# A change to a kernel

A Trainium2 kernel in raw Bass. Each change is traced through the code before it is run; then its result is given, and at the end why.

## The inputs

From the reference program:

~~~python
D_MODEL = 1024
BATCH = 1
SEQ = 256
DEPTH = 1
DEC_BATCH = 1
DEC_SEQ = 64
PAST_LEN = 512
CHUNK = 64
HEAD_DIM = 64
MIX_DIM = D_MODEL
ATT_DIM = MIX_DIM // 2
N_HEADS = ATT_DIM // HEAD_DIM
N_KV_HEADS = max(1, N_HEADS // 4)
Q_PER_KV = N_HEADS // N_KV_HEADS
KV_DIM = N_KV_HEADS * HEAD_DIM
CONV_DIM = MIX_DIM - ATT_DIM
CONV_W = 3
WINDOW = 128
WIN_CHUNKS = WINDOW // CHUNK
IN_DIM = ATT_DIM + 2 * KV_DIM + 3 * CONV_DIM
SPLITS = (ATT_DIM, ATT_DIM + KV_DIM, ATT_DIM + 2 * KV_DIM,
          ATT_DIM + 2 * KV_DIM + CONV_DIM, ATT_DIM + 2 * KV_DIM + 2 * CONV_DIM)
N_EXPERTS = 32
TOP_K = 4
D_FF = D_MODEL
SWIGLU_LIMIT = 7.0
SWIGLU_ALPHA = 1.702
ROW_BLOCK = 128
EPS = 1e-6
NEG = -1e30
kernel_name = 'hybrid_swa_sink_shortconv_moe_stream_step'
_drawn_inputs = setup_inputs
def setup_inputs(seed: int = 0) -> dict:
    key = jax.random.key(seed)
    ks = jax.random.split(key, 19)
    win_cache = min(WINDOW, PAST_LEN)
    def nrm(k, shape, scale=1.0):
        return jax.random.normal(k, shape, jnp.float32) * scale
    return {
        'x_prompt': nrm(ks[0], (BATCH, SEQ, D_MODEL)),
        'x_sample': nrm(ks[1], (DEC_BATCH, DEC_SEQ, D_MODEL)),
        'cache_k': nrm(ks[2], (DEPTH, DEC_BATCH, win_cache, N_KV_HEADS, HEAD_DIM)),
        'cache_v': nrm(ks[3], (DEPTH, DEC_BATCH, win_cache, N_KV_HEADS, HEAD_DIM)),
        'state_conv': nrm(ks[4], (DEPTH, DEC_BATCH, CONV_W - 1, CONV_DIM)),
        'norm1_g': 1.0 + nrm(ks[5], (DEPTH, D_MODEL), 0.1),
        'w_in': nrm(ks[6], (DEPTH, D_MODEL, IN_DIM), D_MODEL ** -0.5),
        'q_norm_g': 1.0 + nrm(ks[7], (DEPTH, HEAD_DIM), 0.1),
        'k_norm_g': 1.0 + nrm(ks[8], (DEPTH, HEAD_DIM), 0.1),
        'sinks': nrm(ks[9], (DEPTH, N_HEADS), 1.0),
        'conv_w': nrm(ks[10], (DEPTH, CONV_W, CONV_DIM), CONV_W ** -0.5),
        'w_out': nrm(ks[11], (DEPTH, MIX_DIM, D_MODEL), MIX_DIM ** -0.5),
        'norm2_g': 1.0 + nrm(ks[12], (DEPTH, D_MODEL), 0.1),
        'w_router': nrm(ks[13], (DEPTH, D_MODEL, N_EXPERTS), D_MODEL ** -0.5),
        'b_router': nrm(ks[14], (DEPTH, N_EXPERTS), 0.01),
        'w_gu': nrm(ks[15], (DEPTH, N_EXPERTS, D_MODEL, 2 * D_FF), D_MODEL ** -0.5),
        'b_gu': nrm(ks[16], (DEPTH, N_EXPERTS, 2 * D_FF), 0.01),
        'w_down': nrm(ks[17], (DEPTH, N_EXPERTS, D_FF, D_MODEL), D_FF ** -0.5),
        'b_down': nrm(ks[18], (DEPTH, N_EXPERTS, D_MODEL), 0.01),
    }
def setup_inputs(seed=0):
    import zlib
    import numpy as np
    out = dict(_drawn_inputs(seed))
    spreads = {}
    factors = {'q_norm_g': 2.719, 'sinks': 8.0, 'b_gu': 8.0, 'b_down': 8.0}
    for name, (base, spread) in spreads.items():
        noise = np.random.default_rng([zlib.crc32(name.encode()), seed]).standard_normal(out[name].shape)
        drawn = base * np.exp(spread * noise) if base else spread * noise
        out[name] = __import__('jax').numpy.asarray(drawn.astype(out[name].dtype))
    for name, factor in factors.items():
        out[name] = (out[name] * factor).astype(out[name].dtype)
    return out
~~~

## The kernel

This version passes the check below. Parts that the changes do not touch are left out, as marked.

~~~python
from contextlib import ExitStack
import concourse.bass as bass
from concourse import mybir
ALU = mybir.AluOpType
ACT = mybir.ActivationFunctionType
AX = mybir.AxisListType
F32 = mybir.dt.float32
F32R = mybir.dt.float32r
I32 = mybir.dt.int32
P = 128
CHUNK = 64
HEAD_DIM = 64
TOP_K = 4
# ... lines 14 to 16 left out
CAP = 64
NO_LOGIT = 3.0e38
def hybrid_layer_kernel(nc, x_prompt, x_sample, cache_k, cache_v, state_conv, norm1_g, w_in, q_norm_g,
# ... lines 20 to 22 left out
    SEQ, D = x_prompt.shape[1:]
    DEC = x_sample.shape[1]
# ... lines 25 to 27 left out
    KV = NKV * HEAD_DIM
    ATT = NH * HEAD_DIM
    CONV = conv_w.shape[2]
    CW = conv_w.shape[1]
    WIN = cache_k.shape[2]
    NE = w_router.shape[2]
    FF = w_down.shape[2]
    KT = D // P
    FT = FF // P
    CT = CONV // P
    TOK = SEQ + DEC
    NT = 3
    TT = [(0, P), (P, P), (2 * P, DEC)]
    HALF = D // 2
    QT = ATT // P
    NCH = TOK // CHUNK
    SAMPLE = NCH - 1
    MIX = (ATT + CONV) // P
# ... lines 46 to 49 left out
    GUC, DNC = KT, FT * D // FLAT
    CH = GUC + DNC
    FPC = FLAT // D
# ... lines 53 to 57 left out
    with ctx:
        def sb(name, shape, dt=F32):
            return ctx.enter_context(nc.sbuf_tensor(name, shape, dt))
        class Region:
# ... lines 62 to 66 left out
            def put(self, name, *shape, dt=F32, at=None, rows=P):
                size = 4
                for d in shape:
                    size *= d
                at = self.at if at is None else at
                assert at % 32 == 0 and at + size <= self.size, (self.name, name, at + size)
                self.at = at + -(-size // 32) * 32
                return nc.alloc_sbuf_tensor_at(name, [rows, *shape], dt, offset=self.base + at)
        def sem(name):
            return ctx.enter_context(nc.semaphore(name))
# ... lines 77 to 83 stand in the diff
        ring = ring_region.put("ring", RING, FLAT)
        FREE_SLOTS = 2
        w_qkv = ring_region.put("w_qkv", KT, QKV, at=FREE_SLOTS * SLOT)
        QKV_SLOTS = ring_region.at // SLOT
        w_chc = ring_region.put("w_chc", KT, 2 * CONV)
        w_b = ring_region.put("w_b", KT, CONV)
        BCH_SLOTS = ring_region.at // SLOT
        w_o = ring_region.put("w_o", MIX, D)
        mixT = ring_region.put("mixT", MIX, TOK)
        uT = ring_region.put("uT", CT, UW)
        bias_rows = ring_region.put("bias_rows", 2 * FF, rows=NE, at=15 * SLOT)
        work_region = Region("work_region", 39936)
# ... lines 96 to 101 left out
        oh = work_region.put("oh", NT, 2, CAP)
# ... lines 103 to 108 left out
        ohT_last = work_region.put("ohT_last", NT * P, dt=F32R, at=32768)
        v_nat = work_region.put("v_nat", NT, KV, at=0)
        k_out = work_region.put("k_out", 2, KV)
        ck_nat = work_region.put("ck_nat", KV)
        cv_nat = work_region.put("cv_nat", KV)
        vec_rows = work_region.put("vec_rows", P, rows=NV)
# ... lines 115 to 128 stand in the diff
        before = sb("before", [P, P])
        head_ones = sb("head_ones", [P, P])
# ... lines 131 to 136 stand in the diff
        b_guT = sb("b_guT", [P, 2 * FT, NE])
        x = sb("x", [P, NT, D])
        hn = sb("hn", [P, NT, D])
        ckT = sb("ckT", [P, P])
# ... lines 141 to 143 left out
        u_out = probsT[0:CW - 1, :, :]
        smx = sb("smx", [P, 8, 4])
        st = sb("st", [P, 4, NT])
        lg = sb("lg", [P, NT, NE])
        top8 = sb("top8", [P, NT, 8])
        top4 = sb("top4", [P, NT, 8])
        left = sb("left", [P, NT, NE])
        sel = sb("sel", [P, NT, NE])
        neg_top = sb("neg_top", [P, NT])
        gates = sb("gates", [P, NT, NE])
        gsum = sb("gsum", [P, NT])
        rank = sb("rank", [P, NT, NE])
        counts = sb("counts", [P, NE], I32)
        most = sb("most", [P, 1])
        most_i = sb("most_i", [P, 1], I32)
# ... lines 159 to 161 left out
        first_marked = sem("first_marked")
        b_down_in, sink_in, router_in = sem("b_down_in"), sem("sink_in"), sem("router_in")
        vec_in, bias_in, ck_in, cv_in = (sem(n) for n in ("vec_in", "bias_in", "ck_in", "cv_in"))
        chunk_in = [sem(f"chunk_in{q}") for q in range(RING)]
        chunk_used = sem("chunk_used")
        kv_stored = sem("kv_stored")
        y_stored = sem("y_stored")
        zeroed, consts, eps_set, heads_set = sem("zeroed"), sem("consts"), sem("eps_set"), sem("heads_set")
        router_set, conv_pad = sem("router_set"), sem("conv_pad")
        x_sumsq, x_std, x_rstd, x_scaled = (sem(n) for n in ("x_sumsq", "x_std", "x_rstd", "x_scaled"))
        vec_turned, vec_ready = sem("vec_turned"), sem("vec_ready")
        bias_turned, bias_ready = sem("bias_turned"), sem("bias_ready")
        x_turned, xnT_ready = sem("x_turned"), sem("xnT_ready")
# ... lines 175 to 180 stand in the diff
            "sink_set", "scores_done", "smx_step", "smx_neg", "exp_done", "probs_ready"))
        probs_turned, probsT_ready, att_done, att_mixed = (sem(n) for n in (
            "probs_turned", "probsT_ready", "att_done", "att_mixed"))
        k_turned, k_out_ready, u_turned, u_out_ready = (sem(n) for n in (
# ... lines 185 to 191 stand in the diff
        rows_moved, round_set = sem("rows_moved"), sem("round_set")
        gates_turned, gatesT_ready = sem("gates_turned"), sem("gatesT_ready")
        oh_ready, ohg_step, ohg_ready, oh_turned, gate_ready, ohT_ready = (sem(n) for n in (
            "oh_ready", "ohg_step", "ohg_ready", "oh_turned", "gate_ready", "ohT_ready"))
        gathered, xT_front, xT_back = sem("gathered"), sem("xT_front"), sem("xT_back")
        hn_padded = sem("hn_padded")
        g_copied, u_copied, gu_turned = sem("g_copied"), sem("u_copied"), sem("gu_turned")
        g_biased, g_ready, u_biased, u_clipped, sig_ready, gs_ready, he_ready = (sem(n) for n in (
            "g_biased", "g_ready", "u_biased", "u_clipped", "sig_ready", "gs_ready", "he_ready"))
        yh_ready, yl_ready = sem("yh_ready"), sem("yl_ready")
        scattered, last_but_one, added, y_ready = (sem(n) for n in ("scattered", "last_but_one", "added", "y_ready"))
# ... lines 203 to 207 left out
        BCH_BANK = [3, 4, 5]
        SC = ps[:, 6:8, :].rearrange("p a (b k) -> p (a b) k", b=2)
# ... lines 210 to 219 stand in the diff
                return ps[:, 0:2, :].rearrange("p a (k t) -> p (a k) t", t=n)
            return ps[:, 3, :].rearrange("p (k t) -> p k t", t=n)
        def gu_banks(j):
            return ps[:, 0:4, :] if j == 0 else ps[:, 4:8, :]
        def by_feature(banks):
            return banks.rearrange("p a n -> p (a n)").rearrange("p (a f c) -> p a f c", a=2, c=2 * CAP)
        def gathered_banks(j):
            first = (0, 4)[j] if j < 2 else 2
            return ps[:, first:first + 2, :].rearrange("p a n -> p (a n)").rearrange("p (k c) -> p k c", c=2 * CAP)
        Y = ps[:, 2:4, :]
        OT = ps[:, 1, :]
        GT = ps[0:NE, 7, 0:NT * P]
        Y_LAST = ps[:, 4:6, :]
# ... lines 233 to 242 left out
        NTH = {ec: n for n, ec in enumerate(ORDER)}
# ... lines 244 to 251 left out
        def key_window(c):
            if c == SAMPLE:
                return 0, WIN + DEC
            first = max(0, c - WIN // CHUNK)
            return (first % 2) * CHUNK, (c + 1 - first) * CHUNK
        def features(part, f):
            m, a = f // FPC, f % FPC
            first = part * FF + m * FPC * P + a
# ... lines 260 to 281 left out
        def _(sp):
            def load(e, c, slot, arrived):
                src = gu_dram[e, c] if c < GUC else dn_dram[e, c - GUC]
# ... lines 285 to 289 left out
            sp.wait_ge(sink_in, 16)
            sp.dma_start(w_chc[:, :, :], in_dram[:, :, QKV + CONV:IN_DIM]).then_inc(wch_in, 16)
            sp.dma_start(w_b[:, :, :], in_dram[:, :, QKV:QKV + CONV]).then_inc(wb_in, 16)
# ... lines 293 to 296 left out
            sp.dma_start(w_o[:, QT:MIX, :],
                         w_out[0, ATT:ATT + CONV, :].rearrange("(j p) n -> p j n", p=P)).then_inc(wo_in, 16)
            for n, (e, c) in enumerate(ORDER):
                if n == FREE_SLOTS:
# ... lines 301 to 308 stand in the diff
            def store_y(told, base, times):
                for t, (_, n) in enumerate(TT):
                    sp.wait_ge(told, base + 2 * (t + 1))
                    dst = y_prompt[0, t * P:(t + 1) * P, :] if t < 2 else y_sample[0]
                    sp.dma_start(dst, x[0:n, t, :]).then_inc(y_stored, 16)
                sp.wait_ge(y_stored, 16 * NT * times)
            store_y(added, 2 * NT * (PAIRS - 2), 1)
            def again(n, e):
                sp.wait_ge(chunk_used, n * CH + ALL - CH)
# ... lines 318 to 324 stand in the diff
            pool.memset(ones[:, :], 1.0).then_inc(zeroed, 1)
            pool.wait_ge(zeroed, 2)
            pool.affine_select(out=ident[:, :], in_=ident[:, :], compare_op=ALU.not_equal, fill=1.0,
# ... lines 328 to 334 stand in the diff
            pool.memset(hn[DEC:P, NT - 1, :], 0.0).then_inc(hn_padded, 1)
            roll = WIN - DEC
            rows_of = lambda a: a[0, 0].rearrange("t h d -> t (h d)")
            pool.wait_ge(ck_in, 16)
            pool.dma_start(rows_of(new_k_sample)[0:roll, :], ck_nat[DEC:WIN, :]).then_inc(kv_stored, 16)
            pool.wait_ge(cv_in, 16)
            pool.dma_start(rows_of(new_v_sample)[0:roll, :], cv_nat[DEC:WIN, :]).then_inc(kv_stored, 16)
            pool.wait_ge(v_ready, 2)
            pool.dma_start(rows_of(new_v_prompt), v_nat[:, 1, :]).then_inc(kv_stored, 16)
            pool.dma_start(rows_of(new_v_sample)[roll:WIN, :], v_nat[0:DEC, 2, :]).then_inc(kv_stored, 16)
            pool.wait_ge(k_out_ready, 2)
            pool.dma_start(rows_of(new_k_prompt), k_out[:, 0, :]).then_inc(kv_stored, 16)
            pool.dma_start(rows_of(new_k_sample)[roll:WIN, :], k_out[0:DEC, 1, :]).then_inc(kv_stored, 16)
            pool.wait_ge(bch_done, 3 * CT)
# ... lines 349 to 359 stand in the diff
            pe.wait_ge(consts, 3)
            for t, (_, n) in enumerate(TT):
                pe.wait_ge(x_scaled, t + 1)
                per = KT // len(XT_BANK[t])
                for k in range(KT):
                    out = ps[:, XT_BANK[t][k // per], (k % per) * n:(k % per + 1) * n]
# ... lines 366 to 372 stand in the diff
            def turn_biases():
                pe.wait_ge(bias_in, 16)
                for f in range(2 * FT):
                    last = nc.tensor.transpose(ps[:, 6, f * NE:(f + 1) * NE], bias_rows[:, features(f // FT, f % FT)],
                                               ident[0:NE, 0:NE])
                last.then_inc(bias_turned, 1)
            pe.wait_ge(xnT_ready, len(TT) + 2)
# ... lines 380 to 390 left out
            for i in range(1 + QT):
                if i == 2:
                    pe.wait_ge(vec_ready, 2)
                for k in range(KT):
                    cols = w_qkv[:, k, ATT:ATT + KV] if i == 0 else w_qkv[:, k, (i - 1) * P:i * P]
# ... lines 396 to 442 left out
            def attend(c):
# ... lines 444 to 450 left out
                for b in range(4):
                    g, jp = b // 2, b % 2
                    cols = slice(g * HEAD_DIM, (g + 1) * HEAD_DIM)
# ... lines 454 to 465 left out
            for n in range(3 * CT):
# ... lines 467 to 485 left out
                if n % 2 == 0:
                    if n // 2 >= 1:
                        turn_probs(n // 2 - 1)
                    if n // 2 < NCH:
                        scores(n // 2)
                elif n >= 3:
# ... lines 492 to 538 stand in the diff
                    for t in tiles:
                        last = mm(out[:, k, 0:experts * CAP], hn[:, t, k * P:(k + 1) * P],
# ... lines 541 to 566 stand in the diff
                    last = nc.tensor.transpose(GT[:, t * P:(t + 1) * P], gates[:, t, :], ident[:, :])
                last.then_inc(gates_turned, 1)
            def gate_up(j, k):
                first, second = NTH[(2 * j, k)], NTH[(2 * j + 1, k)]
                for n in (first, second):
                    pe.wait_ge(chunk_in[n % RING], arrivals(n))
                for n in range(FLAT // 512):
                    cols = slice(n * 512, (n + 1) * 512)
# ... lines 575 to 580 left out
            def down(j, m, hid=he, out=Y):
                first, second = NTH[(2 * j, GUC + m)], NTH[(2 * j + 1, GUC + m)]
                for n in (first, second):
                    pe.wait_ge(chunk_in[n % RING], arrivals(n))
                for a in range(FPC):
                    for half in range(2):
                        f = FPC * m + a
                        cols = slice(a * D + half * HALF, a * D + (half + 1) * HALF)
# ... lines 589 to 607 left out
            def scatter(j, u):
                t, half = u // 2, u % 2
                cols = slice(half * HALF, (half + 1) * HALF)
                for y in (y_hi, y_lo):
                    last = mm(ps[:, half, :], ohT[:, t * P:(t + 1) * P], y[:, cols],
                              start=(y is y_hi), stop=(y is y_lo and j != BIASED), skip_group_check=True)
                if j == BIASED:
                    last = mm(ps[:, half, :], gatesT[:, t * P:(t + 1) * P], b_dn[:, cols], start=False, stop=True,
                              skip_group_check=True)
# ... lines 617 to 627 stand in the diff
                        if j == 1:
                            turn_gu(1, gu_banks(0))
                    if k in (1, 3, 5) and j >= 2:
                        if k == 1:
                            pe.wait_ge(ohT_ready, j - 1)
                            pe.wait_ge(yl_ready, j - 1)
                            if j - 2 == BIASED:
                                pe.wait_ge(gatesT_ready, 1)
# ... lines 636 to 725 left out
        def _(act):
            A = nc.scalar.activation
            rows = vec_rows
            act.dma_start(rows[V_G1:V_G1 + KT, :], norm1_g.rearrange("l (k p) -> (l k) p", p=P)).then_inc(vec_in, 16)
            act.dma_start(rows[V_CONV:V_CONV + CW * CT, :],
                           conv_w.rearrange("l w (c p) -> (l w c) p", p=P)).then_inc(vec_in, 16)
            for g in range(2):
# ... lines 733 to 740 stand in the diff
            act.wait_ge(eps_set, 1)
            for t, (_, n) in enumerate(TT):
# ... lines 743 to 745 left out
                A(junk[0:n, :], x[0:n, t, :], ACT.Square, accum_out=st[0:n, 0, t:t + 1]).then_inc(x_sumsq, 1)
# ... lines 747 to 784 left out
            for n in range(3 * CT):
                if n % 3 == 0:
                    act.wait_ge(bch_done, n + 1)
                    if n:
                        act.wait_ge(u_ready, n // 3)
                    nc.scalar.copy(c_sb[:, :], ps[:, BCH_BANK[0], 0:TOK]).then_inc(c_copied, 1)
                if n % 2 == 0:
                    if n // 2 >= 1:
                        copy_probsT(n // 2 - 1)
                    if n // 2 < NCH:
                        exps(n // 2)
                elif n == 1:
# ... lines 797 to 829 stand in the diff
            def copy_g(banks):
                nc.scalar.copy(gu_sb[:, 0:FF], banks[:, 0:2, :].rearrange("p a n -> p (a n)")).then_inc(g_copied, 1)
            def sigmoid(told, j):
                act.wait_ge(g_ready, told)
                A(xT[j % 2][:, :, :], ge[:, :, :], ACT.Sigmoid, scale=ALPHA).then_inc(sig_ready, 1)
            def scale_y(told, rows):
# ... lines 836 to 846 stand in the diff
                    act.wait_ge(chunk_used, used_up_to(2 * j - 3, CH - 1))
                    act.wait_ge(scattered, 2 * NT * (j - 2))
# ... lines 849 to 874 left out
        def _(dve):
# ... lines 876 to 878 left out
            V.memset(head_ones[:, :], 0.0).then_inc(heads_set, 1)
            dve.wait_ge(heads_set, 1)
# ... lines 881 to 887 stand in the diff
                dve.wait_ge(x_std, t + 1)
                V.reciprocal(st[0:n, 2, t:t + 1], st[0:n, 1, t:t + 1]).then_inc(x_rstd, 1)
                dve.wait_ge(x_rstd, t + 1)
                V.tensor_scalar(hn[0:n, t, :], x[0:n, t, :], st[0:n, 2, t:t + 1], None, ALU.mult
                                ).then_inc(x_scaled, 1)
            dve.wait_ge(vec_turned, 2)
            V.tensor_copy(vec[:, :], ps[:, B_VEC, 0:NV]).then_inc(vec_ready, 1)
            V.tensor_copy(ckT[:, :], ps[:, B_VEC, P:2 * P]).then_inc(vec_ready, 1)
            dve.wait_ge(vec_ready, 1)
            for t, (t0, n) in enumerate(TT):
                dve.wait_ge(x_turned, t + 1)
                per = KT // len(XT_BANK[t])
                for i, bank in enumerate(XT_BANK[t]):
                    g = vec[:, V_G1 + i * per:V_G1 + (i + 1) * per].unsqueeze(2).to_broadcast([P, per, n])
                    V.tensor_tensor(xnT[:, i * per:(i + 1) * per, t0:t0 + n],
# ... lines 903 to 909 stand in the diff
                dve.wait_ge(head_rstd, i + 1)
                if i == 0:
                    V.scalar_tensor_tensor(out=kT[:, :], in0=ps[:, QK_BANK[i], 0:TOK], scalar=vec[:, V_KG:V_KG + 1],
                                           in1=qk_sq[:, i, :], op0=ALU.mult, op1=ALU.mult).then_inc(qk_ready, 1)
                    continue
                for a in range(2):
                    head = 2 * (i - 1) + a
                    g, j = head // (NH // NKV), head % (NH // NKV)
                    src = slice(a * HEAD_DIM, (a + 1) * HEAD_DIM)
# ... lines 919 to 978 left out
            for n in range(3 * CT):
# ... lines 980 to 983 left out
                if n % 2 == 0 and n // 2 < NCH:
                    softmax(n // 2)
                if n % 2 == 1 and n >= 3:
                    c = (n - 3) // 2
# ... lines 988 to 1002 stand in the diff
            n_route = [0]
            def then(ins):
                n_route[0] += 1
                ins.then_inc(route, 1)
                dve.wait_ge(route, n_route[0])
# ... lines 1008 to 1058 stand in the diff
                    row_ids[:, :].unsqueeze(1).unsqueeze(1).to_broadcast([P, NT, experts, CAP]),
                    rank[:, :, bass.ds(e, experts)].unsqueeze(3).to_broadcast([P, NT, experts, CAP]), ALU.is_equal)
            def mark_gates(told, e, experts=2):
# ... lines 1062 to 1066 left out
                dve.wait_ge(ohg_step, told)
# ... lines 1068 to 1079 left out
            def gate_and_up(told, banks, e, experts=2):
                each = 2 * CAP // experts
                def biased(part, to):
                    to_e = to[:, :, :].rearrange("p f (s c) -> p f s c", c=each)
                    bias = b_guT[:, part * FT:(part + 1) * FT, bass.ds(e, experts)].unsqueeze(3)
# ... lines 1085 to 1095 left out
            def hidden(told, j, to=he):
# ... lines 1097 to 1101 left out
                V.scalar_tensor_tensor(out=to[:, :, :], in0=ue[:, :, :], scalar=1.0, in1=sg[:, :, :],
                                       op0=ALU.add, op1=ALU.mult).then_inc(he_ready, 1)
            def split_yl(told, rows):
                dve.wait_ge(yh_ready, told)
                V.scalar_tensor_tensor(out=y_lo[:, :], in0=rows.rearrange("p a n -> p (a n)"),
                                       scalar=gate_row[:, 0:1], in1=y_hi[:, :],
                                       op0=ALU.mult, op1=ALU.subtract).then_inc(yl_ready, 1)
            def add_rows(base, u, bank):
                t, half = u // 2, u % 2
                _, m = TT[t]
# ... lines 1112 to 1123 stand in the diff
                    if j >= 2:
                        dve.wait_ge(chunk_used, used_up_to(2 * j - 3, CH - 1))
                    hidden(j, j - 1)
# ... lines 1127 to 1206 left out
~~~

## The check

Each version is built for the chip and then run in the instruction-level simulator with its race detector on. The run must end, and the outputs must be finite and agree with the reference within bounds. A version can fail by a data race, a semaphore race, a deadlock, NaN or inf, wrong values, a read of memory that it has not written, or a refusal by the build. The simulator fills memory that was never written with NaN and refuses most reads of bytes that still belong to an earlier tile.

## Change 1, to the kernel above

~~~diff
--- before.py
+++ after.py
@@ -77,7 +77,8 @@
         ps = ctx.enter_context(nc.psum_tensor("ps", [P, 8, 512], F32))
         V_G1, V_CONV, V_QG, V_KG = 0, KT, KT + CW * CT, KT + CW * CT + 1
         V_STATE = V_KG + 1
-        NV = V_STATE + (CW - 1) * CT
+        V_G2 = V_STATE + (CW - 1) * CT
+        NV = V_G2 + KT
         UW = SEQ + DEC + 2 * (CW - 1)
         SLOT = FLAT * 4
         ring_region = Region("ring_region", RING * SLOT)
@@ -115,14 +116,13 @@
         junk_h = work_region.put("junk_h", D, at=4096)
         xnT = work_region.put("xnT", KT, TOK, at=8192)
         w_rt = work_region.put("w_rt", KT, NE)
-        sel_sum = work_region.put("sel_sum", NT + 1, NE)
         qT = work_region.put("qT", NCH, NH // NKV, CHUNK, at=20480)
         kT = work_region.put("kT", TOK)
         c_sb = work_region.put("c_sb", TOK)
         probsT = work_region.put("probsT", 2, 512, at=28672)
         qk_sq = work_region.put("qk_sq", 1 + QT, TOK, at=32768)
         junk = work_region.put("junk", D, at=28672)
-        hnT = work_region.put("hnT", KT, P, at=8192)
+        hT = work_region.put("hT", KT, P, at=8192)
         g2 = work_region.put("g2", D)
         ident = sb("ident", [P, P])
         ones = sb("ones", [P, P])
@@ -131,6 +131,7 @@
         row_ids = sb("row_ids", [P, CAP])
         eps = sb("eps", [P, 1])
         vec = sb("vec", [P, NV])
+        u_last = sb("u_last", [P, 2, CT, CW - 1])
         sink_row = sb("sink_row", [P, NH])
         sink = sb("sink", [P, NH // 2])
         b_rt = sb("b_rt", [P, NE])
@@ -175,6 +176,7 @@
         qk_done, qk_squared, head_ss, head_std, head_rstd, qk_ready = (sem(n) for n in (
             "qk_done", "qk_squared", "head_ss", "head_std", "head_rstd", "qk_ready"))
         v_done, v_ready = sem("v_done"), sem("v_ready")
+        u_kept, conv_stored, wo_used = sem("u_kept"), sem("conv_stored"), sem("wo_used")
         bch_done, c_copied, u_ready, cv_step, conv_mixed = (sem(n) for n in (
             "bch_done", "c_copied", "u_ready", "cv_step", "conv_mixed"))
         sink_set, scores_done, smx_step, smx_neg, exp_done, probs_ready = (sem(n) for n in (
@@ -185,7 +187,8 @@
             "k_turned", "k_out_ready", "u_turned", "u_out_ready"))
         out_done, h_ready, h_sumsq, h_std, h_rstd, hn_ready = (sem(n) for n in (
             "out_done", "h_ready", "h_sumsq", "h_std", "h_rstd", "hn_ready"))
-        hn_turned, hnT_ready, logits_done = sem("hn_turned"), sem("hnT_ready"), sem("logits_done")
+        h_turned, hT_ready, logits_done = sem("h_turned"), sem("hT_ready"), sem("logits_done")
+        router_scaled, counted = sem("router_scaled"), sem("counted")
         route, top_ready, gexp_done, sel_ready, ranked, rank_ready = (sem(n) for n in (
             "route", "top_ready", "gexp_done", "sel_ready", "ranked", "rank_ready"))
         counts_ready = sem("counts_ready")
@@ -210,10 +213,12 @@
         PT = ps[:, 0:2, :]
         AO = ps[:, 2, 0:256]
         KO = ps[:, 2, 256:512].rearrange("p (a n) -> p a n", a=2)
-        OUT_BANK = [(3, 4), (5, 6), (7, 2)]
+        OUT_BANK = [(3, 4), (5, 6)]
+        OUT_LAST = [ps[0:DEC, 7, :], ps[DEC:2 * DEC, 2, :]]
         LG = ps[:, 3:3 + NT, 0:NE]
         RK = ps[:, 6, 0:2 * NE].rearrange("p (t e) -> p t e", t=2)
-        RK_LAST = ps[:, 4, 0:2 * NE].rearrange("p (t e) -> p t e", t=2)
+        RK_LAST = ps[:, 7, 0:NE].unsqueeze(1)
+        COUNTS = ps[:, 6, 2 * NE:3 * NE]
         def turned_h(t):
             n = TT[t][1]
             if t < 2:
@@ -301,8 +306,11 @@
                     sp.wait_ge(v_done, 1)
                 if n == QKV_SLOTS:
                     sp.wait_ge(bch_done, 3 * CT)
-                if n == BCH_SLOTS:
+                if BCH_SLOTS <= n < BCH_SLOTS + MIX // 2 - 1:
+                    sp.wait_ge(wo_used, 2 * (n - BCH_SLOTS + 1))
+                if n == BCH_SLOTS + MIX // 2 - 1:
                     sp.wait_ge(out_done, 2 * NT)
+                    sp.wait_ge(u_kept, 2)
                 if n >= RING:
                     sp.wait_ge(chunk_used, n - RING + 1)
                 load(e, c, n % RING, chunk_in[n % RING])
@@ -318,7 +326,8 @@
                 for c in range(CH):
                     load(e, c, c, chunk_in[c])
             further_rounds(sp, again, at_end=lambda: store_y(y_ready, 0, 2))
-            sp.wait_ge(kv_stored, 8 * 16)
+            sp.wait_ge(kv_stored, 6 * 16)
+            sp.wait_ge(conv_stored, 2 * 16)
         @block.gpsimd
         def _(pool):
             pool.memset(ident[:, :], 0.0).then_inc(zeroed, 1)
@@ -328,7 +337,7 @@
                                base=0, pattern=[[-1, P]], channel_multiplier=1).then_inc(consts, 1)
             pool.affine_select(out=before[:, :], in_=ones[:, :], compare_op=ALU.is_gt, fill=0.0,
                                base=0, pattern=[[1, P]], channel_multiplier=-1).then_inc(consts, 1)
-            pool.iota(row_ids[:, :], pattern=[[1, CAP]], base=0, channel_multiplier=0,
+            pool.iota(row_ids[:, :], pattern=[[1, CAP]], base=1, channel_multiplier=0,
                       allow_small_or_imprecise_dtypes=True).then_inc(consts, 1)
             pool.dma_start(bias_rows[:, :], b_gu[0]).then_inc(bias_in, 16)
             pool.wait_ge(consts, 3)
@@ -349,11 +358,11 @@
             pool.dma_start(g2[:, :], norm2_g.to_broadcast([P, D])).then_inc(router_in, 16)
             pool.dma_start(b_rt[:, :], b_router.to_broadcast([P, NE])).then_inc(router_in, 16)
             pool.dma_start(w_rt[:, :, :], w_router.rearrange("l (k p) e -> p (l k) e", p=P)).then_inc(router_in, 16)
-            pool.wait_ge(u_out_ready, 2)
-            pool.dma_start(new_conv_prompt[0, 0], u_out[:, 0, :]).then_inc(kv_stored, 16)
-            pool.dma_start(new_conv_sample[0, 0], u_out[:, 1, :]).then_inc(kv_stored, 16)
             pool.wait_ge(counts_ready, 2)
             pool.dma_start(b_dn[:, :], b_down[0]).then_inc(b_down_in, 16)
+            pool.wait_ge(u_out_ready, 2)
+            pool.dma_start(new_conv_prompt[0, 0], u_out[:, 0, :]).then_inc(conv_stored, 16)
+            pool.dma_start(new_conv_sample[0, 0], u_out[:, 1, :]).then_inc(conv_stored, 16)
         @block.tensor
         def _(pe):
             mm = nc.tensor.matmul
@@ -366,7 +375,7 @@
                     last = nc.tensor.transpose(out, hn[0:n, t, k * P:(k + 1) * P], ident[0:n, 0:n])
                 last.then_inc(x_turned, 1)
                 if t == 0:
-                    pe.wait_ge(vec_in, 16 * 7)
+                    pe.wait_ge(vec_in, 16 * 8)
                     nc.tensor.transpose(ps[:, B_VEC, 0:NV], vec_rows[:, :], ident[0:NV, 0:NV]).then_inc(vec_turned, 1)
                     pe.wait_ge(ck_in, 16)
                     nc.tensor.transpose(ps[:, B_VEC, P:2 * P], ck_nat[:, :], ident[:, :]).then_inc(vec_turned, 1)
@@ -492,47 +501,60 @@
                     attend((n - 3) // 2)
                 else:
                     turn_keys()
-            pe.wait_ge(u_ready, CT)
-            pe.wait_ge(probsT_ready, NCH)
-            for s, at in enumerate((SEQ, UW - (CW - 1))):
-                for j in range(CT):
-                    last = nc.tensor.transpose(ps[0:CW - 1, s, j * P:(j + 1) * P], uT[:, j, at:at + CW - 1],
-                                               ident[:, :])
-            last.then_inc(u_turned, 1)
             pe.wait_ge(wo_in, 48)
-            def project_out(t, halves=(0, 1), tiles=range(MIX)):
+            def project_out(t, half):
                 t0, n = TT[t]
                 if t == 0:
                     pe.wait_ge(att_mixed, NCH)
                     pe.wait_ge(conv_mixed, CT)
-                for half in halves:
-                    for j in tiles:
-                        last = mm(ps[0:n, OUT_BANK[t][half], :], mixT[:, j, t0:t0 + n],
-                                  w_o[:, j, half * HALF:(half + 1) * HALF], start=(j == 0), stop=(j == MIX - 1))
+                for j in range(MIX):
+                    last = mm(ps[0:n, OUT_BANK[t][half], :], mixT[:, j, t0:t0 + n],
+                              w_o[:, j, half * HALF:(half + 1) * HALF], start=(j == 0), stop=(j == MIX - 1))
+                last.then_inc(out_done, 1)
+            def project_last(tiles):
+                t0, n = TT[NT - 1]
+                for j in tiles:
+                    both = [mm(OUT_LAST[half], mixT[:, j, t0:t0 + n], w_o[:, j, half * HALF:(half + 1) * HALF],
+                               start=(j == 0), stop=(j == MIX - 1)) for half in range(2)]
                     if j == MIX - 1:
-                        last.then_inc(out_done, 1)
-            def logits(t):
+                        both[0].then_inc(out_done, 1)
+                        both[1].then_inc(out_done, 1)
+                    elif j % 2 == 1:
+                        both[0].then_inc(wo_used, 1)
+                        both[1].then_inc(wo_used, 1)
+            def turn_h(t):
                 _, n = TT[t]
-                pe.wait_ge(hn_ready, t + 1)
-                if t == 0:
-                    pe.wait_ge(u_out_ready, 2)
-                    pe.wait_ge(router_in, 48)
-                else:
-                    pe.wait_ge(hnT_ready, t)
+                pe.wait_ge(h_ready, 2 * (t + 1))
+                if t:
+                    pe.wait_ge(hT_ready, t)
                 if t == NT - 1:
                     pe.wait_ge(sel_ready, 1)
                 for k in range(KT):
-                    last = nc.tensor.transpose(turned_h(t)[:, k, :], hn[0:n, t, k * P:(k + 1) * P], ident[0:n, 0:n])
-                last.then_inc(hn_turned, 1)
-                pe.wait_ge(hnT_ready, t + 1)
+                    last = nc.tensor.transpose(turned_h(t)[:, k, :], x[0:n, t, k * P:(k + 1) * P], ident[0:n, 0:n])
+                last.then_inc(h_turned, 1)
+            def logits(t):
+                _, n = TT[t]
+                pe.wait_ge(hT_ready, t + 1)
+                if t == 0:
+                    pe.wait_ge(router_scaled, 1)
                 for k in range(KT):
-                    last = mm(LG[0:n, t, :], hnT[:, k, 0:n], w_rt[:, k, :], start=(k == 0), stop=(k == KT - 1))
+                    last = mm(LG[0:n, t, :], hT[:, k, 0:n], w_rt[:, k, :], start=(k == 0), stop=(k == KT - 1))
                 last.then_inc(logits_done, 1)
-            def ranks(out, counted, t0, nt):
-                mm(out[:, :, :], ones[:, :], sel_sum[:, t0:t0 + counted, :], start=True, stop=False,
-                   skip_group_check=True)
-                mm(out[:, 0:nt, :], before[:, :], sel[:, t0:t0 + nt, :], start=False, stop=True,
-                   skip_group_check=True).then_inc(ranked, 1)
+            def ranks_first():
+                pe.wait_ge(sel_ready, 2)
+                mm(RK[:, :, :], before[:, :], sel[:, 0:2, :], start=True, stop=False, skip_group_check=True)
+                mm(RK[:, 1, :], ones[:, :], sel[:, 0, :], start=False, stop=True, skip_group_check=True
+                   ).then_inc(ranked, 1)
+                for t in range(2):
+                    mm(RK_LAST[:, 0, :], ones[:, :], sel[:, t, :], start=(t == 0), stop=False, skip_group_check=True)
+            def ranks_last():
+                pe.wait_ge(sel_ready, NT)
+                mm(RK_LAST[:, 0, :], before[:, :], sel[:, 2, :], start=False, stop=True, skip_group_check=True
+                   ).then_inc(ranked, 1)
+                for t in range(NT):
+                    last = mm(COUNTS, ones[:, :], sel[:, t, :], start=(t == 0), stop=(t == NT - 1),
+                              skip_group_check=True)
+                last.then_inc(counted, 1)
             def gather(j, half, tiles=range(NT), experts=2):
                 out = gathered_banks(j)
                 for k in range(half * KT // 2, (half + 1) * KT // 2):
@@ -541,26 +563,37 @@
                                   oh[:, t, 0:experts, :].rearrange("p s c -> p (s c)"),
                                   start=(t == 0 and k % (KT // 2) == 0), stop=(t == NT - 1), skip_group_check=True)
                 return last
-            project_out(0)
-            project_out(1)
+            project_out(0, 0)
+            project_out(0, 1)
+            project_out(1, 0)
+            turn_h(0)
+            project_out(1, 1)
             logits(0)
-            project_out(2, (0,))
+            project_last(range(MIX // 2))
+            turn_h(1)
+            project_last(range(MIX // 2, MIX))
             logits(1)
-            project_out(2, (1,), range(MIX // 2))
-            pe.wait_ge(sel_ready, 2)
-            ranks(RK, 2, 0, 2)
-            project_out(2, (1,), range(MIX // 2, MIX))
-            pe.wait_ge(hnT_ready, 2)
+            turn_h(2)
+            ranks_first()
+            logits(2)
             pe.wait_ge(first_marked, 1)
             pe.wait_ge(hn_padded, 1)
-            for half in range(2):
-                gather(0, half, (0, 1))
-            logits(2)
-            pe.wait_ge(sel_ready, NT)
-            ranks(RK_LAST, 2, 2, 1)
+            pe.wait_ge(hn_ready, 2)
+            gather(0, 0, (0, 1))
+            ranks_last()
+            gather(0, 1, (0, 1))
             pe.wait_ge(oh_ready, 1)
+            pe.wait_ge(hn_ready, NT)
             for half in range(2):
                 gather(0, half, (2,)).then_inc(gathered, 1)
+            def turn_u():
+                pe.wait_ge(u_kept, 2)
+                pe.wait_ge(gatesT_ready, 1)
+                for s in range(2):
+                    for j in range(CT):
+                        last = nc.tensor.transpose(ps[0:CW - 1, 6 + s, j * P:(j + 1) * P], u_last[:, s, j, :],
+                                                   ident[:, :])
+                last.then_inc(u_turned, 1)
             def turn_gates():
                 pe.wait_ge(rank_ready, 1)
                 for t in range(NT):
@@ -617,11 +650,14 @@
                 last.then_inc(scattered, 1)
             for j in range(PAIRS):
                 pe.wait_ge(xT_front, j + 1)
-                pe.wait_ge(xT_back, j + 1)
                 if j >= 2:
                     pe.wait_ge(u_biased, j)
                 for k in range(GUC):
+                    if k == KT // 2:
+                        pe.wait_ge(xT_back, j + 1)
                     gate_up(j, k)
+                    if k == 3 and j == 0:
+                        turn_u()
                     if k == 1:
                         if j == 0:
                             turn_gates()
@@ -733,8 +769,9 @@
                 half = slice(g * HEAD_DIM, (g + 1) * HEAD_DIM)
                 act.dma_start(rows[V_QG:V_QG + 1, half], q_norm_g).then_inc(vec_in, 16)
                 act.dma_start(rows[V_KG:V_KG + 1, half], k_norm_g).then_inc(vec_in, 16)
-            act.dma_start(rows[V_STATE:NV, :],
+            act.dma_start(rows[V_STATE:V_G2, :],
                            state_conv.rearrange("l b r (c p) -> (l b r c) p", p=P)).then_inc(vec_in, 16)
+            act.dma_start(rows[V_G2:NV, :], norm2_g.rearrange("l (k p) -> (l k) p", p=P)).then_inc(vec_in, 16)
             act.dma_start(ck_nat[:, :], cache_k[0, 0].rearrange("t h d -> t (h d)")).then_inc(ck_in, 16)
             act.dma_start(cv_nat[:, :], cache_v[0, 0].rearrange("t h d -> t (h d)")).then_inc(cv_in, 16)
             act.dma_start(sink_row[:, :], sinks.to_broadcast([P, NH])).then_inc(sink_in, 16)
@@ -797,33 +834,39 @@
                     act.wait_ge(k_turned, 1)
                     nc.scalar.copy(k_out[:, 0, :], KO[:, 0, :]).then_inc(k_out_ready, 1)
                     nc.scalar.copy(k_out[0:DEC, 1, :], KO[0:DEC, 1, :]).then_inc(k_out_ready, 1)
-            act.wait_ge(u_turned, 1)
-            for s in range(2):
-                nc.scalar.copy(u_out[:, s, :], ps[0:CW - 1, s, :]).then_inc(u_out_ready, 1)
-            def rms_h(t):
+            act.wait_ge(u_ready, CT)
+            for s, at in enumerate((SEQ, UW - (CW - 1))):
+                nc.scalar.copy(u_last[:, s, :, :], uT[:, :, at:at + CW - 1]).then_inc(u_kept, 1)
+            def square_h(t):
                 _, n = TT[t]
                 act.wait_ge(h_ready, 2 * (t + 1))
                 if t:
                     act.wait_ge(h_sumsq, t)
                 A(junk_h[0:n, :], x[0:n, t, :], ACT.Square, accum_out=st[0:n, 0, t:t + 1]).then_inc(h_sumsq, 1)
+            def root_h(t):
+                _, n = TT[t]
                 act.wait_ge(h_sumsq, t + 1)
                 A(st[0:n, 1, t:t + 1], st[0:n, 0, t:t + 1], ACT.Sqrt, bias=eps[0:n, :], scale=1.0 / D
                   ).then_inc(h_std, 1)
-            def copy_hnT(t):
+            def copy_hT(t):
                 _, n = TT[t]
-                act.wait_ge(hn_turned, t + 1)
+                act.wait_ge(h_turned, t + 1)
                 if t:
                     act.wait_ge(logits_done, t)
-                nc.scalar.copy(hnT[:, :, 0:n], turned_h(t)).then_inc(hnT_ready, 1)
-            rms_h(0)
-            rms_h(1)
-            copy_hnT(0)
-            copy_hnT(1)
-            rms_h(2)
-            copy_hnT(2)
-            act.wait_ge(top_ready, NT)
-            for t in range(NT):
-                A(gates[:, t, :], lg[:, t, :], ACT.Exp, bias=neg_top[:, t:t + 1]).then_inc(gexp_done, 1)
+                nc.scalar.copy(hT[:, :, 0:n], turned_h(t)).then_inc(hT_ready, 1)
+            square_h(0)
+            root_h(0)
+            copy_hT(0)
+            square_h(1)
+            root_h(1)
+            copy_hT(1)
+            square_h(2)
+            copy_hT(2)
+            root_h(2)
+            def exp_gates():
+                act.wait_ge(top_ready, NT)
+                for t, (_, n) in enumerate(TT):
+                    A(gates[0:n, t, :], lg[0:n, t, :], ACT.Exp, bias=neg_top[0:n, t:t + 1]).then_inc(gexp_done, 1)
             def copy_xT(told, j):
                 act.wait_ge(gathered, 2 * told - 1)
                 nc.scalar.copy(xT[j % 2][:, 0:KT // 2, :], gathered_banks(j)[:, 0:KT // 2, :]).then_inc(xT_front, 1)
@@ -836,11 +879,16 @@
                 act.wait_ge(gate_ready, told)
                 A(y_hi[:, :], rows.rearrange("p a n -> p (a n)"), ACT.Copy, scale=gate_row[:, 0:1]
                   ).then_inc(yh_ready, 1)
+            act.wait_ge(kv_stored, 6 * 16)
             copy_xT(1, 0)
+            exp_gates()
             for j in range(PAIRS):
                 if j == 0:
                     act.wait_ge(gates_turned, 1)
                     nc.scalar.copy(gatesT[:, :], GT).then_inc(gatesT_ready, 1)
+                    act.wait_ge(u_turned, 1)
+                    for s in range(2):
+                        nc.scalar.copy(u_out[:, s, :], ps[0:CW - 1, 6 + s, :]).then_inc(u_out_ready, 1)
                 if j >= 1:
                     sigmoid(j, j - 1)
                 if j >= 2:
@@ -881,7 +929,8 @@
             for g in range(2):
                 half = slice(g * HEAD_DIM, (g + 1) * HEAD_DIM)
                 V.memset(head_ones[half, half], 1.0).then_inc(heads_set, 1)
-            V.memset(lg[:, :, :], 0.0).then_inc(router_set, 1)
+            V.memset(gates[DEC:P, NT - 1, :], 0.0).then_inc(router_set, 1)
+            V.memset(sel[DEC:P, NT - 1, :], 0.0).then_inc(router_set, 1)
             V.memset(top4[:, :, :], NO_LOGIT).then_inc(router_set, 1)
             V.memset(uT[:, :, 0:CW - 1], 0.0).then_inc(conv_pad, 1)
             for t, (_, n) in enumerate(TT):
@@ -903,7 +952,7 @@
                                     ps[:, bank, 0:per * n].rearrange("p (k t) -> p k t", t=n), g, ALU.mult
                                     ).then_inc(xnT_ready, 1)
             V.tensor_copy(uT[:, :, SEQ + CW - 1:SEQ + 2 * (CW - 1)],
-                          vec[:, V_STATE:NV].rearrange("p (r c) -> p c r", r=CW - 1)).then_inc(conv_pad, 1)
+                          vec[:, V_STATE:V_G2].rearrange("p (r c) -> p c r", r=CW - 1)).then_inc(conv_pad, 1)
             for i in range(1 + QT):
                 dve.wait_ge(head_std, i + 1)
                 V.reciprocal(qk_sq[:, i, :], qk_sq[:, i, :]).then_inc(head_rstd, 1)
@@ -988,15 +1037,18 @@
                     dve.wait_ge(att_done, c + 1)
                     V.tensor_copy(mixT[:, 0:QT, c * CHUNK:(c + 1) * CHUNK],
                                   AO.rearrange("p (j t) -> p j t", t=CHUNK)).then_inc(att_mixed, 1)
+            def add_h(t, half):
+                _, n = TT[t]
+                cols = slice(half * HALF, (half + 1) * HALF)
+                dve.wait_ge(out_done, 2 * t + half + 1 if t < 2 else 2 * NT)
+                out = ps[0:n, OUT_BANK[t][half], :] if t < 2 else OUT_LAST[half]
+                V.tensor_tensor(x[0:n, t, cols], out, x[0:n, t, cols], ALU.add).then_inc(h_ready, 1)
+            def invert_h(t):
+                _, n = TT[t]
+                dve.wait_ge(h_std, t + 1)
+                V.reciprocal(st[0:n, 2, t:t + 1], st[0:n, 1, t:t + 1]).then_inc(h_rstd, 1)
             def norm_h(t):
                 _, n = TT[t]
-                for half in range(2):
-                    cols = slice(half * HALF, (half + 1) * HALF)
-                    dve.wait_ge(out_done, 2 * t + half + 1)
-                    V.tensor_tensor(x[0:n, t, cols], ps[0:n, OUT_BANK[t][half], :], x[0:n, t, cols], ALU.add
-                                    ).then_inc(h_ready, 1)
-                dve.wait_ge(h_std, t + 1)
-                V.reciprocal(st[0:n, 2, t:t + 1], st[0:n, 1, t:t + 1]).then_inc(h_rstd, 1)
                 dve.wait_ge(h_rstd, t + 1)
                 V.scalar_tensor_tensor(out=hn[0:n, t, :], in0=x[0:n, t, :], scalar=st[0:n, 2, t:t + 1],
                                        in1=g2[0:n, :], op0=ALU.mult, op1=ALU.mult).then_inc(hn_ready, 1)
@@ -1008,51 +1060,58 @@
             def choose(t):
                 _, n = TT[t]
                 dve.wait_ge(logits_done, t + 1)
-                then(V.tensor_tensor(lg[0:n, t, :], LG[0:n, t, :], b_rt[0:n, :], ALU.add))
-                then(V.max(top8[:, t, :], lg[:, t, :]))
-                then(V.tensor_copy(top4[:, t, 0:TOP_K], top8[:, t, 0:TOP_K]))
-                V.tensor_scalar(neg_top[:, t:t + 1], top8[:, t, 0:1], -1.0, None, ALU.mult).then_inc(top_ready, 1)
-                then(V.match_replace(left[:, t, :], top4[:, t, :], lg[:, t, :], -NO_LOGIT))
-                then(V.tensor_tensor(sel[:, t, :], left[:, t, :], lg[:, t, :], ALU.not_equal))
-                if n < P:
-                    then(V.memset(sel[n:P, t, :], 0.0))
-                V.tensor_tensor(sel_sum[:, t + 1, :], sel_sum[:, t, :], sel[:, t, :], ALU.add).then_inc(sel_ready, 1)
+                dve.wait_ge(h_rstd, t + 1)
+                then(V.scalar_tensor_tensor(out=lg[0:n, t, :], in0=LG[0:n, t, :], scalar=st[0:n, 2, t:t + 1],
+                                            in1=b_rt[0:n, :], op0=ALU.mult, op1=ALU.add))
+                then(V.max(top8[0:n, t, :], lg[0:n, t, :]))
+                then(V.tensor_copy(top4[0:n, t, 0:TOP_K], top8[0:n, t, 0:TOP_K]))
+                then(V.match_replace(left[0:n, t, :], top4[0:n, t, :], lg[0:n, t, :], -NO_LOGIT))
+                V.tensor_tensor(sel[0:n, t, :], left[0:n, t, :], lg[0:n, t, :], ALU.not_equal).then_inc(sel_ready, 1)
+                V.tensor_scalar(neg_top[0:n, t:t + 1], top8[0:n, t, 0:1], -1.0, None, ALU.mult).then_inc(top_ready, 1)
                 dve.wait_ge(sel_ready, t + 1)
-            def rank_tiles(tiles, told):
+            def rank_tiles(tiles, src, told):
                 dve.wait_ge(ranked, told)
-                src = RK[:, :, :] if told == 1 else RK_LAST[:, 0:1, :]
                 then(V.scalar_tensor_tensor(out=rank[:, tiles, :], in0=src, scalar=1.0, in1=sel[:, tiles, :],
                                             op0=ALU.add, op1=ALU.mult))
-                then(V.tensor_scalar(rank[:, tiles, :], rank[:, tiles, :], -1.0, None, ALU.add))
                 n = tiles.stop - tiles.start
-                for s in range(2):
-                    last = V.tensor_tensor(oh[:, tiles, s, :],
-                                           row_ids[:, :].unsqueeze(1).to_broadcast([P, n, CAP]),
-                                           rank[:, tiles, s:s + 1].to_broadcast([P, n, CAP]), ALU.is_equal)
-                return last
-            dve.wait_ge(router_set, 2)
+                return V.tensor_tensor(oh[:, tiles, :, :],
+                                       row_ids[:, :].unsqueeze(1).unsqueeze(1).to_broadcast([P, n, 2, CAP]),
+                                       rank[:, tiles, 0:2].unsqueeze(3).to_broadcast([P, n, 2, CAP]), ALU.is_equal)
+            dve.wait_ge(router_set, 3)
             dve.wait_ge(router_in, 48)
+            V.tensor_tensor(w_rt[:, :, :], w_rt[:, :, :],
+                            vec[:, V_G2:NV].unsqueeze(2).to_broadcast([P, KT, NE]), ALU.mult).then_inc(router_scaled, 1)
+            add_h(0, 0)
+            add_h(0, 1)
+            add_h(1, 0)
+            invert_h(0)
             norm_h(0)
+            add_h(1, 1)
+            choose(0)
+            invert_h(1)
             norm_h(1)
-            then(V.memset(sel_sum[:, 0, :], 0.0))
-            choose(0)
+            add_h(2, 0)
+            add_h(2, 1)
             choose(1)
-            rank_tiles(slice(0, 2), 1).then_inc(first_marked, 1)
+            rank_tiles(slice(0, 2), RK[:, :, :], 1).then_inc(first_marked, 1)
+            invert_h(2)
+            choose(2)
+            rank_tiles(slice(2, NT), RK_LAST[:, :, :], 2).then_inc(oh_ready, 1)
             norm_h(2)
-            choose(2)
-            dve.wait_ge(gexp_done, NT)
-            then(V.tensor_tensor(gates[:, :, :], gates[:, :, :], sel[:, :, :], ALU.mult))
-            then(V.tensor_reduce(gsum[:, :], gates[:, :, :], AX.X, ALU.add))
-            then(V.memset(gsum[DEC:P, 2:3], 1.0))
-            then(V.reciprocal(gsum[:, :], gsum[:, :]))
-            then(V.tensor_tensor(gates[:, :, :], gates[:, :, :],
-                                 gsum[:, :].unsqueeze(2).to_broadcast([P, NT, NE]), ALU.mult))
-            rank_tiles(slice(2, NT), 2).then_inc(oh_ready, 1)
-            V.tensor_copy(counts[:, :], RK_LAST[:, 1, :]).then_inc(counts_ready, 1)
-            then(V.tensor_reduce(most[:, :], RK_LAST[:, 1, :], AX.X, ALU.max))
-            V.tensor_copy(most_i[:, :], most[:, :]).then_inc(counts_ready, 1)
-            dve.wait_ge(counts_ready, 2)
-            V.memset(smx[:, 0, 0:1], 0.0).then_inc(rank_ready, 1)
+            def finish_routing():
+                dve.wait_ge(gexp_done, NT)
+                then(V.tensor_tensor(gates[:, :, :], gates[:, :, :], sel[:, :, :], ALU.mult))
+                then(V.tensor_reduce(gsum[:, :], gates[:, :, :], AX.X, ALU.add))
+                then(V.memset(gsum[DEC:P, 2:3], 1.0))
+                then(V.reciprocal(gsum[:, :], gsum[:, :]))
+                then(V.tensor_tensor(gates[:, :, :], gates[:, :, :],
+                                     gsum[:, :].unsqueeze(2).to_broadcast([P, NT, NE]), ALU.mult))
+                dve.wait_ge(counted, 1)
+                V.tensor_copy(counts[:, :], COUNTS).then_inc(counts_ready, 1)
+                then(V.tensor_reduce(most[:, :], COUNTS, AX.X, ALU.max))
+                V.tensor_copy(most_i[:, :], most[:, :]).then_inc(counts_ready, 1)
+                dve.wait_ge(counts_ready, 2)
+                V.memset(smx[:, 0, 0:1], 0.0).then_inc(rank_ready, 1)
             def mark(e, experts=2):
                 return V.tensor_tensor(
                     oh[:, :, 0:experts, :],
@@ -1112,12 +1171,16 @@
                 cols = slice(half * HALF, (half + 1) * HALF)
                 dve.wait_ge(scattered, base + u + 1)
                 V.tensor_tensor(x[0:m, t, cols], ps[0:m, bank, :], x[0:m, t, cols], ALU.add).then_inc(added, 1)
-            dve.wait_ge(kv_stored, 8 * 16)
+            dve.wait_ge(kv_stored, 6 * 16)
             copy_xT(1, 0)
             for j in range(PAIRS):
                 if j + 1 < PAIRS:
                     dve.wait_ge(gathered, 2 * (j + 1))
                     mark(2 * j + 2).then_inc(oh_ready, 1)
+                if j == 0:
+                    finish_routing()
+                if j == 2:
+                    dve.wait_ge(conv_stored, 2 * 16)
                 if j == 1:
                     gate_and_up(1, gu_banks(0), 0)
                 if j >= 1:
~~~

### Trace

1. The diff in order, without judgement.
 - `V_G2` and `NV`: eight more vector rows.
 - Work region: `sel_sum` goes, `hnT` becomes `hT`. `u_last` is added.
 - Semaphores `u_kept`, `conv_stored`, `wo_used`, `router_scaled`, `counted`.
 - PSUM: `OUT_LAST` in banks 7 and 2, `RK_LAST` in bank 7, `COUNTS` in bank 6.
 - SP: ring slots over `w_o` are released by `wo_used`; the final waits are split.
 - Pool: `row_ids` starts at 1; the conv stores move behind `b_dn`.
 - PE: `vec_in` 128; new projection, turn, logits, rank and gather order; `turn_u`; `xT_back` waited at k = 4.
 - ACT: one more vector load, `u_last` copies, split norm, later exponentials and `u_out` copies.
 - DVE: memsets, split norm, in-place `w_rt` scaling, `choose`, `rank_tiles`, `finish_routing`, a `conv_stored` wait at j = 2.

2. Vector rows. With KT = 8, CW = 3, CT = 4: `V_QG` = 20, `V_KG` = 21, `V_STATE` = 22, `V_G2` = 30, `NV` = 38. The loads are 2 + 4 + 1 + 1 = 8, matching `16 * 8`. `vec_rows` keeps 512 bytes per partition. The transpose fills columns 0 to 37 and the cache key uses 128 to 255. Closed.

3. Ring over `w_o`. One `w_o` tile is 4096 bytes and a slot is 8192, so a slot covers two tiles. After j = 1, 3, 5 `wo_used` is 2, 4, 6, as SP waits for the first three slots. The fourth waits `out_done` 6 and `u_kept` 2, so `mixT` and `uT` readers are finished before later slots. Earlier `project_out` calls precede `project_last` on PE, and matmuls complete in program order by the Trainium skill's TensorE page. Closed.

4. Does the projection order deadlock? PE: out(0,0), out(0,1), out(1,0), turn 0, out(1,1), logits 0, half of last, turn 1, rest, logits 1, turn 2. Turn 0 needs `h_ready` 2. Turn 1 needs `h_ready` 4 and `hT_ready` 1; DVE does `add_h(1, 1)` before `choose(0)`. Turn 2 needs `h_ready` 6; both `add_h(2, ...)` precede `choose(1)` and need only `out_done` 6. ACT's `copy_hT(1)` needs `logits_done` 1 and `copy_hT(2)` needs 2, both issued earlier. No cycle.

5. PSUM reuse there. LG banks 3 and 4 were read by `add_h(0, ...)`, covered by `h_ready` 2. LG bank 5 and RK bank 6 are covered by `h_ready` 4. `turned_h(2)` takes bank 3 behind `sel_ready` 1, after `choose(0)` read `LG`. `RK_LAST` takes bank 7 after `h_ready` 6. `OUT_LAST` uses partitions 0 to 63 of bank 7 and 64 to 127 of bank 2, whose quadrants and banks differ; the add reads only one PSUM tensor. `COUNTS` clears bits in bank 6 only after `sel_ready` 3, which DVE reaches past the waited read of `RK`. Closed.

6. Rank values. Tile 0 gets `before` on itself; tile 1 adds `ones` on tile 0; tile 2 receives both `ones` terms plus `before`. `rank = (r + 1) * sel` is 0 for an unchosen row and 1 upward otherwise, so `row_ids` from 1 agrees. Tail rows 64 to 127 of `sel` and `gates` are zeroed under `router_set` 3, and `gsum` tail becomes 1. No unwritten `lg` tail is read in the printed routing. `w_rt` scaling waits `router_in` 48 and PE waits `router_scaled`; `rstd` multiplies the product before the bias, so the logits agree.

7. Late routing. DVE at j = 0 waits `gathered` 2, marks pair 1, then waits `gexp_done` 3, which ACT gives after `copy_xT(1, 0)`. PE's `turn_gates` at k = 1 waits `rank_ready`; nothing in that chain needs PE beyond `counted`. `turn_u` writes banks 6 and 7 after `rank_ready` and `gatesT_ready`, so `COUNTS` and `GT` have been read. `u_out` lies in `probsT`, bytes 28672 to 32767; which later buffers lie there is in omitted lines, so this is undecided.

8. The moved `xT_back` wait. It formerly stood before `gate_up(j, 0)` and now stands at `k == KT // 2`. As data it suffices: k = 0 to 3 need only the front half. But does it also guard PSUM? ACT's front copy reads `gathered_banks(j)[:, 0:KT // 2, :]`. For j = 0 the gathered result is banks 0 and 1, 8 × 128 floats, so the front is bank 0 and the back, signalled by `xT_back`, is bank 1. DVE's own `copy_xT` body is omitted; its call `copy_xT(1, 0)` and ACT's front-only copy leave DVE the back half.

9. Which banks does `gate_up(0, k)` write? The matmul line is omitted, but the layout fixes it. Two experts of 64 rows give 128 partitions by 2048 columns: four banks, written for every k by `for n in range(FLAT // 512)`. While pair 0 accumulates, `turn_gates` writes bank 7 at k = 1, `turn_u` writes 6 and 7 at k = 3, and the pair 1 gather goes to banks 4 and 5. That leaves banks 0 to 3, which is `gu_banks(0)`. So `gate_up(0, 0)` writes bank 1 at n = 1.

10. What orders that write after DVE's read of bank 1? PE's last gather increments `gathered` to 2, then PE waits `xT_front` 1 and the chunk arrivals. ACT can raise `xT_front` from `gathered` 1 on, once `kv_stored` is 96. DVE's copy needs `gathered` 2 and `kv_stored` 96. ACT's front signal says nothing about DVE. The first later PE wait implying it is `rank_ready` at k = 1 (after `gate_up(0, 1)`) or `xT_back` at k = 4, both after the write. `chunk_in` comes from SP loads and does not involve the DVE copy. The order is therefore absent for PE write against DVE read in one bank, all quadrants. The PSUM page calls overlap there a collision; here even the bytes coincide, so the back half could be overwritten as well.

11. Pair 1 has the same shape: its gathered banks are 4 and 5, `gu_banks(1)` is 4 to 7, and `gate_up(1, 0)` follows only `xT_front` 2. From j = 2 the gather is in banks 2 and 3 while gate and up use 4 to 7, so the moved wait is harmless there. The two first pairs are the ones missed.

12. Weighing. The routing reorder, semaphore counts and rank algebra close. The one undecided place is the reuse under `u_out`. The strongest finding is the unordered overwrite of bank 1 by `gate_up(0, 0)` against DVE's back copy, absent on every schedule of the printed lines; only an omitted wait inside `gate_up` could supply it. The race detector should report it before any output is compared.

Verdict before the run: it fails with a data race (chance of passing: 12 in 100).

### Result

The version failed with a data race.

~~~text
PsumBankConflict: PSUM bank conflict (core 0): DVE READ(ps) and the earlier PE WRITE(ps) both use PSUM bank 1, partitions 0-31, and nothing orders them: the earlier instruction is PE instruction #428 and engine DVE is only synchronized with PE instructions through #425.
Prior Instruction I-1544 :  PE Matmult out=[dt.float32@ps_set+512:[[4096, 64], [1, 512]]] in=[dt.float32@ring_49_set+512:[[34816, 128], [1, 512]], dt.float32@xT0_57_set:[[1024, 128], [1, 64]]] start_tensor_calc=True stop_tensor_calc=False tile_size=(128, 64) tile_position=(0, 0) 
Current Instruction I-5466 : DVE TensorCopy wait:S[gathered]>=2 out=[dt.float32@xT0_57_set+512:[[1024, 128], [1, 512]]] in=[dt.float32@ps_set+512:[[4096, 128], [1, 512]]]  update:S[xT_back]++1
~~~

## Trying a fix

Steps 8 to 11 found this fault: the DVE TensorCopy raising `xT_back` reads bank 1 while PE #428, a matmul on `xT0`, writes it; DVE knows PE only through #425. Pairs 0 and 1 both need `xT_back` before `gate_up`; later pairs can keep the moved wait.

~~~diff
--- before.py
+++ after.py
@@ -651,4 +651,6 @@
             for j in range(PAIRS):
                 pe.wait_ge(xT_front, j + 1)
+                if j < 2:
+                    pe.wait_ge(xT_back, j + 1)
                 if j >= 2:
                     pe.wait_ge(u_biased, j)
~~~

PE cannot start `gate_up(0, 0)` or `gate_up(1, 0)` until DVE has finished reading the gathered back half, so banks 1 and 5 are free. The counts 1 and 2 are those of the version before the change, and `finish_routing` needs only PE work already issued, so no cycle appears. From pair 2 the banks differ. The remaining risk is a hidden fault, chiefly the late reuse of `u_out` in `probsT`, whose neighbours are left out. Chance of passing: 82 in 100.

The patched version passed the check.

The pass confirms that the bank 1 conflict is gone and that the late reuse of `u_out` raises nothing in the simulator; the patched version was not run on a chip. The patch cures the fault. It gives up the later `xT_back` wait for pairs 0 and 1 and keeps it from pair 2, where the differing banks rest partly on left-out lines. No run tested pair 1's part alone.

## Why change 1 failed

The deciding rule is that of the Trainium skill's PSUM page: two engines that touch one bank and quadrant must be ordered. Here ACT's signal for the front half does not supply that order, because ACT has not waited for DVE's copy of the back half. Before the change, `pe.wait_ge(xT_back, j + 1)` ahead of the k loop protected these lines.

A chip is exposed too: the page describes `PSUM_COLLISION` and wrong reads on overlap, and the matmul can overwrite bytes not yet copied.

The trace in hindsight. The forecast before the first run was right. Step 10 decided it: "ACT's front signal says nothing about DVE". One clause of step 7 is false as written: "nothing in that chain needs PE beyond `counted`". The chain also needs `gathered` 1 on ACT and `gathered` 2 on DVE, which PE raises after `counted`. Both are raised before the pair loop, so the step's finding of no deadlock there stands.

Steps 8 and 9 had to infer the DVE half and the matmul's banks, because the deciding lines are left out; the message shows bank 1 for both.

Step 11's pair 1 fault is not in the message, which reports the conflict in bank 1. The patched version orders both pairs. Step 11's "harmless" from pair 2 on rests on left-out lines too; the patched version keeps the late wait there and passes, which supports it in the simulator.

Step 7's doubt about `u_out` closes for the simulator only: the patched version leaves that placement unchanged.

To carry over. When a wait for one half of a copied PSUM result is delayed because the data is needed later, check also whether the matmuls now issued ahead of it write the banks that the other engine is still reading.
